# A change to a kernel

A Trainium2 kernel in Tile. Each change is traced through the code before it is run; then its result is given, and at the end why.

## The inputs

From the reference program:

~~~python
D_MODEL = 1024
BATCH = 1
SEQ = 512
DEPTH = 1
EPS = 1e-6
A_HEAD_DIM = 64
A_HEADS_PER_GROUP = 4
A_GROUPS = ((128, 1), (512, 4), (2048, 16))
A_HEADS = A_HEADS_PER_GROUP * len(A_GROUPS)
A_WIDTH = A_HEADS * A_HEAD_DIM
A_OUT = A_HEADS_PER_GROUP * A_HEAD_DIM
A_ROT_DIM = A_HEAD_DIM // 4
A_ROPE_THETA = 500000.0
B_HEADS = 8
B_NOPE = 64
B_ROPE = 32
B_QK = B_NOPE + B_ROPE
B_V = 64
B_Q_RANK = 512
B_KV_RANK = 256
B_ROPE_THETA = 10000.0
B_BLOCK = 128
B_OUT = B_HEADS * B_V
D_FF = 4 * D_MODEL
IN_A = 3 * A_WIDTH
IN_B = B_Q_RANK + B_KV_RANK + B_ROPE
IN_G = 2 * D_MODEL
IN_TOTAL = IN_A + IN_B + IN_G
CHUNK = 64
Q_BLOCK = 128
NEG_BIG = -1e30
EXP_CLIP = 60.0
D_MIX = D_MODEL
N_MIXERS = 4
GROUP_W = D_MIX // N_MIXERS
S5_CH = 16
S5_GROUPS = GROUP_W // S5_CH
S5_STATE = 64
S5_DT_MIN = 1e-3
S5_DT_MAX = 1e-1
HG_HEADS = 4
HG_DH = GROUP_W // HG_HEADS
FOX_HEADS = 4
FOX_DH = GROUP_W // FOX_HEADS
ML_HEADS = 4
ML_DH = GROUP_W // ML_HEADS
ML_CONV = 4
F32 = jnp.float32
def setup_inputs(seed=0):
    out = dict(first_inputs(seed))
    for name, value in second_inputs(seed + 1).items():
        if name != "x":
            out[name + "_2"] = value
    return out
def setup_inputs(seed=0):
    import zlib
    import numpy as np
    out = dict(_drawn_inputs(seed))
    spreads = {}
    factors = {'b_gate': 7.981,
     's5_lambda_re_2': 64.0,
     's5_c_re_2': 2.726,
     'mix_gain_2': 5.301,
     'ln_mix_pre_2': 3.481,
     'ln_mix_post_2': 4.694,
     'ln_ffn_pre_2': 4.369,
     'ln_ffn_post_2': 22.994,
     's5_b_re_2': 2.791,
     's5_b_im_2': 2.947,
     's5_c_im_2': 5.696}
    for name, (base, spread) in spreads.items():
        noise = np.random.default_rng([zlib.crc32(name.encode()), seed]).standard_normal(out[name].shape)
        drawn = base * np.exp(spread * noise) if base else spread * noise
        out[name] = jnp.asarray(drawn.astype(out[name].dtype))
    for name, factor in factors.items():
        out[name] = (out[name] * factor).astype(out[name].dtype)
    return out
~~~

## The kernel

This version passes the check below. Parts that the changes do not touch are left out, as marked.

~~~python
import math
from contextlib import ExitStack, contextmanager
import numpy as np
import concourse.bass as bass
import concourse.tile as tile
from concourse import mybir
from concourse._compat import with_exitstack
F32 = mybir.dt.float32
F32R = mybir.dt.float32r
BF16 = mybir.dt.bfloat16
U32 = mybir.dt.uint32
I32 = mybir.dt.int32
AF = mybir.ActivationFunctionType
OP = mybir.AluOpType
AX = mybir.AxisListType
D = 1024
T = 512
# ... lines 18 to 25 stand in the diff
    u = {}
    qkv = {"q": 0, "k": 768, "v": 1536}
    def rows(k0, n):
        return [128 * (k0 + i) for i in range(n)]
    for g in range(3):
        for nm in ("q", "k", "v"):
# ... lines 32 to 41 left out
    for p in range(4):
        u["uq", p] = ("mla_w_uq", rows(0, 4), heads((2 * p, 2 * p + 1), 96, 0, 64))
        u["uk", p] = ("mla_w_ukv", rows(0, 2), heads((2 * p, 2 * p + 1), 128, 0, 64))
    for m in range(16):
        u["G", m] = ("w_in", rows(0, 8), list(range(3104 + 128 * m, 3232 + 128 * m)))
    for q in range(2):
# ... lines 48 to 60 stand in the diff
    for nm, c0 in (("hi", 768), ("hg", 1024), ("fv", 1792), ("mv", 2564), ("mo", 2820)):
        c = list(range(c0, c0 + 256))
        if nm == "hi":
# ... lines 64 to 77 stand in the diff
_o = 0
for _k, (_w, _r, _c) in UNITS.items():
    UOFF[_k] = _o
    _o += 128 * len(_r) * len(_c)
WTOTAL = _o
# ... lines 83 to 94 stand in the diff
    inv = f(theta) ** (-(np.arange(half, dtype=f) * f(2.0) / f(rot)))
    ang = tok.astype(f)[:, None] * inv[None, :].astype(f)
    c, s = np.cos(ang).astype(f), np.sin(ang).astype(f)
    return np.concatenate([c, c, -s, s], axis=1)
def _consts():
# ... lines 100 to 110 left out
    ms = [np.where(o, 0.0, NEG) for o in ok]
# ... lines 112 to 128 left out
def _hmasks():
    s = np.arange(128)[:, None] % 64
    t = np.arange(64)[None, :]
    m = [s == t]
    for L in (1, 2, 4, 8, 16, 32):
        m.append((s // (2 * L) == t // (2 * L)) & ((s // L) % 2 == 0) & ((t // L) % 2 == 1))
    return np.concatenate(m, 1).astype(np.uint32)
def pack(inp):
    inp = {k: np.asarray(v) for k, v in inp.items()}
    inp = {k: (v[0] if k.endswith("_2") else v) for k, v in inp.items()}
    wp = np.empty(WTOTAL, np.float32)
    for k, (w, r, c) in UNITS.items():
# ... lines 141 to 144 left out
        cs = slice(c0, c0 + len(c)) if c == list(range(c0, c0 + len(c))) else c
        blk = np.stack([a[i:i + 128][:, cs] for i in r], 1)
        wp[o:o + n] = blk.reshape(-1)
    pv = np.zeros((128, NPV), np.float32)
# ... lines 149 to 154 stand in the diff
        o, n = P2OFF[k]
        p2[0:a.shape[0], o:o + n] = a.reshape(a.shape[0], n)
    def gn(a):
        return a.reshape((8, 2) + a.shape[1:]).transpose((1, 2, 0) + tuple(range(3, a.ndim + 1))).reshape(
# ... lines 159 to 163 left out
    put("bim", gn(inp["s5_b_im_2"]))
    put("cre", gn(inp["s5_c_re_2"].transpose(0, 2, 1)))
    put("cim", gn(inp["s5_c_im_2"].transpose(0, 2, 1)))
    put("d", np.ascontiguousarray(inp["s5_d_2"].reshape(8, 32).T))
# ... lines 168 to 184 stand in the diff
    psum = ctx.enter_context(tc.tile_pool(name="ps", bufs=1, space=bass.MemoryType.PSUM))
    dram = ctx.enter_context(tc.tile_pool(name="scr", bufs=1, space=bass.MemoryType.DRAM))
    class CTX:
        pass
    @contextmanager
    def phase(name, **bufs):
        with ExitStack() as st:
            CTX.bufs = bufs
            for a, n in (("cp", "c"), ("sp", "s"), ("up", "u")):
                setattr(CTX, a, st.enter_context(tc.tile_pool(name=f"{n}_{name}", bufs=1, reuse_waits="tile")))
            yield
    def u(nm="u", dt=F32, tag="u"):
        if tag in GLOBAL:
            return gpool.tile([128, 512], dt, name=nm, tag=tag, bufs=GLOBAL[tag])
        return CTX.up.tile([128, 512], dt, name=nm, tag=tag, bufs=CTX.bufs[tag])
    def acc():
        return psum.tile([128, 512], F32, name="acc", tag="acc", bufs=4)
    def mps():
        return psum.tile([128, 512], F32, name="mps", tag="mps", bufs=2)
    def ops():
        return psum.tile([128, 512], F32, name="ops", tag="ops", bufs=2)
    def small(n, nm="s", bufs=8, p=128):
        return CTX.sp.tile([p, n], F32, name=nm, tag=f"s{nm}", bufs=bufs)
    pv = cp.tile([128, NPV], F32, name="pv")
# ... lines 209 to 211 left out
    cst = cp.tile([128, nr], F32, name="cstt")
# ... lines 213 to 215 left out
    ident, ones, tri = (cv(n) for n in ("ident", "ones", "tri"))
    identb = cp.tile([128, 128], BF16, name="identb")
    def pvc(k, i=0, n=1):
        o, _ = PV[k]
        return pv[:, o + i:o + i + n]
    def wload(keys, pieces=1, between=None, eng=DVE):
        tiles = []
# ... lines 223 to 243 left out
    def ktiles(units, col=0, n=128):
        return [(hi[:, k, col:col + n], lo[:, k, col:col + n]) for hi, lo in units for k in range(hi.shape[1])]
    def wtile(keys, eng=DVE):
        return ktiles([wload([key], eng=eng)[0] for key in keys])
    def wrows(nm, n, eng=DVE):
        return ktiles([wload([(nm, h)], eng=eng)[0] for h in range(len(TMK[n]))], 0, n)
    def mm3(ps, w, x, first, last):
        PE.matmul(ps, lhsT=w[0], rhs=x[0], start=first, stop=False)
        PE.matmul(ps, lhsT=w[0], rhs=x[1], start=False, stop=False)
        PE.matmul(ps, lhsT=w[1], rhs=x[0], start=False, stop=last)
    def split(src, scale=None, tag="u", nm="sp"):
        hi, lo = u(nm + "h", F32R, tag=tag), u(nm + "l", F32R, tag=tag)
# ... lines 256 to 263 left out
        return next(i for i in reversed(nc.cur_bb.bb.instructions) if i.engine == engine)
    ALL = slice(0, T)
    HALF = (slice(0, 256), slice(256, 512))
    def lin(ps, w, xs, ts=ALL, ks=None):
        n = len(xs)
        for k in ks or range(n):
            mm3(ps, w[k], (xs[k][0][:, ts], xs[k][1][:, ts]), k == 0, k == n - 1)
    def lin_fm(xs, keys, eng=DVE):
        ps = acc()
        lin(ps, wtile(keys, eng), xs)
        return ps
    @contextmanager
    def in_order(engine):
        ins = nc.cur_bb.bb.instructions
        mark = ins[-1]
        yield
        start = next(k for k in reversed(range(len(ins))) if ins[k] is mark) + 1
        prev = None
        for i in [i for i in ins[start:] if i.engine == engine]:
            if prev is not None:
                tc.add_manual_dep(i, prev.name, mybir.DependencyInfo(
# ... lines 285 to 301 stand in the diff
            A, B = head[:len(head) // 2], head[len(head) // 2:]
            half = lambda i: (ops if i in spare else acc)()[:, 0:256]
# ... lines 304 to 362 stand in the diff
        def __call__(self, n=1):
            for _ in range(n):
                f = None
                while self.plan:
# ... lines 367 to 375 left out
    def lin_tm(ps, xs, pick, w, c0, n):
        K = len(xs)
        for k in range(K):
            wh, wl = w[k]
            xh, xl = pick(xs[k][0]), pick(xs[k][1])
            mm3(ps, (xh, xl), (wh[:, c0:c0 + n], wl[:, c0:c0 + n]), k == 0, k == K - 1)
    class SumSq:
        def __init__(self):
# ... lines 384 to 390 stand in the diff
                    self.seen = {(h.start, h.stop) for h in HALF}
                    ACT.activation(self.t, src, AF.Square)
                else:
                    for h in HALF:
                        self.add(src[:, h], h, eng)
            elif n not in self.seen:
# ... lines 397 to 403 stand in the diff
                else:
                    (eng or DVE).tensor_tensor(self.t[:, ts], self.t[:, ts], s, op=OP.add)
        def sums(self, picks=None, ts=ALL):
            ps = mps()
# ... lines 408 to 421 left out
    def each(steps):
        for _ in steps:
            pass
    def rsq(dst, src, n, pre=None):
        each(rsq_steps(dst, src, n, pre))
    def rsq_steps(dst, src, n, pre=None):
        m, c = dst.shape
        w = cp.tile([128, 64], F32, name="rsq", tag="rsq", bufs=3)
# ... lines 430 to 439 left out
        for last in (False, False, True):
# ... lines 441 to 453 left out
    def spread(r, n=4):
        ps = mps()
        for i in range(n):
            PE.matmul(ps[:, 128 * i:128 * i + 128], lhsT=r[:, i:i + 1].to_broadcast([128, 128]), rhs=ident,
# ... lines 458 to 550 stand in the diff
        t = small(256, "rope", 2)[0:m]
        t1 = t[:, 0:h * rot].rearrange("p (h r) -> p h r", h=h)
# ... lines 553 to 557 left out
        eng.tensor_tensor(X, t1, t2, op=OP.add)
    def tokpick(j):
        return lambda a: a[:, 128 * j:128 * j + 128]
    def mix1(new):
        H = [u("H", tag="h") for _ in range(KD)]
        ropes = CTX.cp.tile([128, nm_ - nr], F32, name="ropes")
        maskb = CTX.cp.tile([128, 768], BF16, name="maskb")
        def rp(k, i, n):
# ... lines 566 to 572 stand in the diff
                xs.append(split(H[k], pvc("norm_mix_pre", k), tag="xs", nm="x"))
        NZ = 3
        inputs(-1)
        ws = [ktiles([w]) for w in wload([("Bz", m) for m in range(NZ)], 4, inputs)]
# ... lines 577 to 582 left out
        for k in range(KD):
            for m in range(NZ):
                mm3(zp[m], ws[m][k], xs[k], k == 0, k == KD - 1)
        zs, ssz = [], [SumSq(), SumSq()]
        def zsink(m, ps):
# ... lines 588 to 602 stand in the diff
        for c in range(2):
            for j in range(4):
# ... lines 605 to 607 left out
        r2 = small(4, "r2", 1)
# ... lines 609 to 616 left out
        mix = []
        for m in range(8):
# ... lines 619 to 623 left out
            lin(pa, ktiles([ua], 128 * (m % 4)), OA)
            lin(pb, ktiles([ub], 128 * (m % 2)), OB)
            ta, tb = gates[m], gates[8 + m]
            DVE.scalar_tensor_tensor(ta, ta, 1.0, pa, op0=OP.add, op1=OP.mult)
# ... lines 628 to 636 stand in the diff
        scr = dram.tile([3, T, 8], F32, name="scr")
        kpeT = u("kpeT")[0:32]
        QKV = {g: {} for g in range(3)}
        vd = [dram.tile([T, 256], F32, name=f"vd{g}") for g in range(3)]
        def gather_v(g):
            V = QKV[g]["v"] = []
            for b in range(5 if g == 0 else 4):
# ... lines 644 to 649 left out
                if g == 0:
                    lo, hi = max(128 * b - 64, 0), min(128 * b + 64, T)
# ... lines 652 to 762 left out
        st = [small(32, "st", 3) for _ in range(3)]
        stv = [t.rearrange("p (j e) -> p j e", j=4) for t in st]
        pos = {}
        class ItemA:
            def __init__(self, g, j0, e):
                self.g, self.j0, self.e = g, j0, e
                self.step = 2 if g else 1
                self.js = range(j0, j0 + self.step)
                self.nb = len(self.blocks(j0))
                self.W = sum(x[1] for x in self.blocks(j0))
# ... lines 773 to 819 left out
            def out(self):
# ... lines 821 to 823 left out
                po = pos[g, jp].rearrange("p (j h d) -> p j h d", j=2, h=4)
                PTv = self.view(self.PT, self.nb)
                for jj, j in enumerate(self.js):
                    for a in range(2):
                        h = 2 * a + e
                        for b, (c0, w, v) in enumerate(self.blocks(j)):
                            PE.matmul(po[:, j % 2, h], lhsT=PTv[0:w, jj, a, b],
                                      rhs=QKV[g]["v"][v][0:w, 64 * h:64 * h + 64], start=(b == 0),
                                      stop=(b == self.nb - 1))
# ... lines 833 to 839 stand in the diff
                for g in range(3):
                    nc.sync.dma_start(out=s5_[:, o, :, g], in_=scr[g].rearrange(pat, i=4))
# ... lines 842 to 871 left out
            def __init__(self, p, i, e):
                self.p, self.i, self.e = p, i, e
# ... lines 874 to 906 left out
            def end(self, o):
                tp = mps()
                for i in range(4):
                    PE.transpose(tp[:, 128 * i:128 * i + 128], o[:, 128 * i:128 * i + 128], ident)
                OB.append(split(tp, nm="ob", tag="h"))
# ... lines 912 to 969 left out
        fill.plan.extend(gate(m, "g") for m in order[14:16])
# ... lines 971 to 980 stand in the diff
            layer(todo, lambda key: [key], xs, sink, first=0 if g else HEAD, carry=carry)
            lead = 1 if g + 1 < len(sizes) else 0
            layer([x for m in range(n0 + n, n0 + n + lead) for x in tiles(m)], lambda key: [key], xs, sink)
            if g < len(between):
                with ExitStack() as st:
# ... lines 986 to 1005 stand in the diff
        hid = {}
        def sink(key, ps, ts):
            m = key[1]
            if m not in hid:
                hid[m] = u("hidh", F32R, tag="hid"), u("hidl", F32R, tag="hid")
            hi, lo = (t[:, ts] for t in hid[m])
            a = u("relu")[:, ts]
            ACT.activation(a, ps, AF.Relu)
            ACT.activation(hi, a, AF.Square)
# ... lines 1015 to 1028 stand in the diff
        eng.tensor_tensor(t[0], ar, br, op=OP.mult)
        eng.tensor_tensor(t[1], ai, bi, op=OP.mult)
        eng.tensor_tensor(re, t[0], t[1], op=OP.subtract)
        eng.tensor_tensor(t[0], ar, bi, op=OP.mult)
        eng.tensor_tensor(t[1], ai, br, op=OP.mult)
        eng.tensor_tensor(im, t[0], t[1], op=OP.add)
    class S5:
        def scalars(self):
            n5 = P2OFF["gb"][0]
            self.p2 = p2 = CTX.cp.tile([128, n5], F32, name="p2")
# ... lines 1039 to 1189 left out
    def mix2(carry, old, new, s5):
        o2, ow = P2OFF["gb"][0], P2OFF["wglu"][0]
        p2, wglu = CTX.cp.tile([128, ow - o2], F32, name="p2b"), u("wglu")
# ... lines 1193 to 1196 left out
        hm = u("hm", U32)[:, 0:448]
# ... lines 1198 to 1203 left out
        pre = carry[1]
        pre.rows()
        xs, rt, RX = pre.xs, pre.r, pre.R
        first = {}
        def first_sink(key, ps, ts):
            if key not in first:
                first[key] = u(key[0])
            DVE.tensor_tensor(first[key][:, ts], ps, RX[:, ts], op=OP.mult)
        layer([(nm, m) for nm in ("s5u", "hf", "hq") for m in range(2)], lambda key: [key], xs, first_sink,
              first=HEAD, carry=carry)
        rh = CTX.cp.tile([128, 4], F32, name="rh2")
# ... lines 1215 to 1223 stand in the diff
            w, ps = wtile([(nm, m)], eng), acc()
            lin(ps, w, xs, ks=range(0, 4))
            yield
# ... lines 1227 to 1229 left out
        def tm(nm, sink, n=256, eng=DVE):
# ... lines 1231 to 1237 left out
        plan = fill.plan
# ... lines 1239 to 1242 left out
        def two(nm, tag="u"):
# ... lines 1244 to 1316 left out
            DVE.tensor_scalar(hg_, pvc("mix_gain_2", 0, 2), 0.5, None, op0=OP.mult)
# ... lines 1318 to 1365 left out
                end = CTX.sp.tile([128, 4], F32, name="end", tag="end", bufs=3)[:, 0:n]
# ... lines 1367 to 1375 left out
        _, HV = two("hv", "g")
# ... lines 1377 to 1431 left out
            def sink(m, ps):
                z, y = u("cz", tag="g"), u("cy", tag="g")
                DVE.tensor_tensor(z, ps, RX, op=OP.mult)
                cw = lambda i: pc("conv")[:, 4 * (2 * half + m) + i:4 * (2 * half + m) + i + 1]
                ACT.activation(y, z, AF.Copy, scale=cw(3))
                for d in range(1, 4):
                    DVE.scalar_tensor_tensor(y[:, d:T], z[:, 0:T - d], cw(3 - d), y[:, d:T], op0=OP.mult, op1=OP.add)
                ACT.activation(z, y, AF.Tanh, scale=0.5)
                DVE.scalar_tensor_tensor(y, z, 1.0, y, op0=OP.add, op1=OP.mult)
                lst.append(y)
# ... lines 1442 to 1458 left out
            def sink(m, ps):
                for e in range(2):
                    h = 2 * m + e
                    rr = slice(64 * e, 64 * e + 64)
                    t = u("f" + nm, tag="g")
                    POOL.memset(t[64:97], 0.0)
                    DVE.scalar_tensor_tensor(t[0:64], ps[rr], sc, RX[rr], op0=OP.mult, op1=OP.mult)
                    ACT.activation(t[r1:r1 + 1], Frow[32 * h:32 * h + 1], AF.Copy, scale=sg)
                    POOL.memset(t[r2:r2 + 1], 1.0)
                    fqk[nm, h] = t
# ... lines 1469 to 1566 left out
        class Headnorm:
            def __init__(self, O, mul, extra, gi, nm):
                self.O, self.mul, self.extra, self.gi = O, mul, extra, gi
                self.res = [(u(nm + "h", F32R), u(nm + "l", F32R)) for _ in range(2)]
            def part(self, i):
                O = self.O[i]
# ... lines 1573 to 1585 left out
            def end(self, i):
                tp = mps()
                for a in range(2):
                    for j in range(2):
                        PE.transpose(tp[:, 256 * a + 128 * j:256 * a + 128 * j + 128],
                                     self.O[i][:, 256 * j + 128 * a:256 * j + 128 * a + 128], ident)
                for a in range(2):
                    g = pvc("mix_gain_2", self.gi + a)
                    hi, lo = (x[:, HALF[i]] for x in self.res[a])
                    src = tp[:, 256 * a:256 * a + 256]
                    ACT.activation(hi, src, AF.Copy, scale=g)
                    DVE.scalar_tensor_tensor(lo, src, g, hi.bitcast(F32), op0=OP.mult, op1=OP.subtract)
# ... lines 1598 to 1702 left out
        po = [ops(), ops()]
# ... lines 1704 to 1727 left out
        HO, _ = two("ho", "h")
# ... lines 1729 to 1739 left out
        MO, _ = two("mo")
# ... lines 1741 to 1765 left out
        ND = Headnorm(MO, lambda o, i: DVE.scalar_tensor_tensor(o, SOt[i], 1.0, o, op0=OP.add, op1=OP.mult),
                      half, 6, "yd")
# ... lines 1768 to 1787 stand in the diff
            if n == 4:
                ND.part(0)
                ND.part(1)
# ... lines 1791 to 1805 left out
    def ffn2(carry, old, new):
        pre = carry[1]
        pre.rows()
        R = pre.R
        hid, sil = {}, {}
        def sink(key, ps, ts):
            nm, m = key
            if nm == "gate":
                if m not in sil:
                    sil[m] = u("sil")
                a = sil[m][:, ts]
                DVE.tensor_tensor(a, ps, R[:, ts], op=OP.mult)
                ACT.activation(a, a, AF.Silu)
                return
            if m not in hid:
                hid[m] = u("hidh", F32R, tag="g"), u("hidl", F32R, tag="g")
            hi, lo = (t[:, ts] for t in hid[m])
            a = sil[m][:, ts]
# ... lines 1824 to 1833 stand in the diff
    with phase("f1", u=3, hid=14, s5=6):
        carry = ffn1(carry, hd[0], hd[1], s5)
    with phase("m2", u=19):
        carry = mix2(carry, hd[1], hd[2], s5)
    with phase("f2", u=6):
        ffn2(carry, hd[2], out)
def kernel(**inputs):
    import concourse.bacc as bacc
    from concourse.bass_utils import run_bass_kernel_spmd
    arrays = pack(inputs)
# ... lines 1844 to 1852 stand in the diff
~~~

## The check

Each version is built for the chip and then run in the instruction-level simulator with its race detector on. The run must end, and the outputs must be finite and agree with the reference within bounds. A version can fail by a data race, a semaphore race, a deadlock, NaN or inf, wrong values, a read of memory that it has not written, or a refusal by the build. The simulator fills memory that was never written with NaN and refuses most reads of bytes that still belong to an earlier tile. Tile gives a tile its slot at its first write; tiles of one tag take their slots in the order in which the code first writes them, while other ready work may be reordered; a deadlock over slots is found when the kernel is built.

## Change 1, to the kernel above

~~~diff
--- before.py
+++ after.py
@@ -18,8 +18,8 @@
 KD = D // 128
 EPS = 1e-6
 NEG = -1e30
-FF1 = (6, 6, 5, 5, 5, 5)
-FF2 = (8, 8, 6)
+FF1 = (6, 6, 6, 6, 4, 4)
+FF2 = (8, 6, 4, 4)
 TMK = {256: ((0, 4), (4, 4)), 268: ((0, 3), (3, 3), (6, 2)), 288: ((0, 3), (3, 3), (6, 2)),
        384: ((0, 2), (2, 2)), 512: ((0, 2),)}
 def _units():
@@ -48,13 +48,22 @@
         u["oa", q] = ("w_o_a", rows(0, 2), list(range(512 * q, 512 * q + 512)))
     for q in range(4):
         u["ob", q] = ("w_o_b", rows(0, 4), list(range(256 * q, 256 * q + 256)))
-    for m in range(8):
-        u["out", m] = ("w_out", rows(0, 8), list(range(128 * m, 128 * m + 128)))
+    def output(nm, w, ks):
+        for f in range(2):
+            for i in range(0, len(ks), 2):
+                u[nm, f, i // 2] = (w, [128 * k for k in ks[i:i + 2]], list(range(512 * f, 512 * f + 512)))
+    def grouped(nm, w, sizes):
+        for g, n in enumerate(sizes):
+            k0 = sum(sizes[:g])
+            if g + 1 < len(sizes):
+                output((nm, g), w, range(k0, k0 + n))
+            else:
+                for k in range(n):
+                    u[(nm, g), k] = (w, rows(k0 + k, 1), list(range(D)))
+    output("out", "w_out", range(8))
     for m in range(32):
         u["ff1", m] = ("w_ff1", rows(0, 8), list(range(128 * m, 128 * m + 128)))
-    for m in range(8):
-        for g, n in enumerate(FF1):
-            u["ff2", m, g] = ("w_ff2", rows(sum(FF1[:g]), n), list(range(128 * m, 128 * m + 128)))
+    grouped("ff2", "w_ff2", FF1)
     for nm, c0 in (("s5u", 0), ("hq", 256), ("hf", 512), ("fq", 1280), ("fk", 1536), ("mq", 2052), ("mk", 2308)):
         for m in range(2):
             u[nm, m] = ("w_in_2", rows(0, 8), list(range(c0 + 128 * m, c0 + 128 * m + 128)))
@@ -64,14 +73,11 @@
             c += list(range(2048, 2052)) + list(range(3076, 3084))
         for h, (k0, n) in enumerate(TMK[len(c)]):
             u[nm, h] = ("w_in_2", rows(k0, n), c)
-    for m in range(8):
-        u["out2", m] = ("w_out_2", rows(0, 4) + rows(6, 2) + rows(4, 2), list(range(128 * m, 128 * m + 128)))
+    output("out2", "w_out_2", (0, 1, 2, 3, 6, 7, 4, 5))
     for m in range(22):
         u["gate", m] = ("w_ffn_gate_2", rows(0, 8), list(range(128 * m, 128 * m + 128)))
         u["up", m] = ("w_ffn_up_2", rows(0, 8), list(range(128 * m, 128 * m + 128)))
-    for m in range(8):
-        for g, n in enumerate(FF2):
-            u["down", m, g] = ("w_ffn_down_2", rows(sum(FF2[:g]), n), list(range(128 * m, 128 * m + 128)))
+    grouped("down", "w_ffn_down_2", FF2)
     return u
 UNITS = _units()
 UOFF = {}
@@ -83,12 +89,12 @@
 PV = {}
 _n = 0
 for _k, _c in (("norm_mix_pre", 8), ("b_gate", 16), ("mla_q_norm", 4), ("mla_kv_norm", 2),
-               ("norm_mix_post", 8), ("norm_mlp_pre", 8), ("norm_mlp_post", 8),
-               ("mix_gain_2", 8), ("ln_mix_pre_2", 8), ("ln_mix_post_2", 8), ("ln_ffn_pre_2", 8),
-               ("ln_ffn_post_2", 8), ("hgrn_lb_logits_2", 2)):
+               ("norm_mlp_pre", 8), ("mix_gain_2", 8), ("ln_mix_pre_2", 8), ("ln_ffn_pre_2", 8),
+               ("hgrn_lb_logits_2", 2)):
     PV[_k] = (_n, _c)
     _n += _c
 NPV = _n
+GV = ("norm_mix_post", "norm_mlp_post", "ln_mix_post_2", "ln_ffn_post_2")
 def _rope(tok, theta, rot):
     half = rot // 2
     f = np.float32
@@ -149,6 +155,7 @@
     for k, (o, n) in PV.items():
         pv[:, o:o + n] = inp[k].reshape(n, 128).T
     xT = np.ascontiguousarray(inp["x"].reshape(T, KD, 128).transpose(2, 1, 0))
+    gv = np.ascontiguousarray(np.broadcast_to(np.concatenate([inp[k] for k in GV])[None, :], (128, len(GV) * D)))
     cst = np.concatenate([CONSTS[k] for k in COFF], 1)
     p2 = np.zeros((128, NP2), np.float32)
     def put(k, a):
@@ -168,17 +175,14 @@
     put("gb", np.broadcast_to(inp["gate_bias_2"][None, :], (128, 12)))
     put("conv", inp["mlstm_conv_w_2"].reshape(4, 4, 128).transpose(2, 1, 0))
     put("wglu", inp["s5_w_glu_2"].reshape(2, 128, 256).transpose(1, 0, 2))
-    return {"xT": xT, "wp": wp, "pv": pv, "cst": np.ascontiguousarray(cst), "p2": p2, "hm": _hmasks()}
+    return {"xT": xT, "xt": np.ascontiguousarray(inp["x"].reshape(T, D)), "gv": gv, "wp": wp, "pv": pv, "cst": np.ascontiguousarray(cst), "p2": p2, "hm": _hmasks()}
 @with_exitstack
 def program(ctx: ExitStack, tc: tile.TileContext, A, out):
     nc = tc.nc
     PE, ACT, DVE, POOL = nc.tensor, nc.scalar, nc.vector, nc.gpsimd
     GLOBAL = {"xs": 16, "h": 8, "g": 18}
     WB = (3, 5)
-    WEAVE = (12, 3)
-    LAST = 5
-    LASTP = (0, 3, 6)
-    HEAD, TAIL = 6, 3
+    HEAD = 6
     cp = ctx.enter_context(tc.tile_pool(name="cst", bufs=1))
     wpool = ctx.enter_context(tc.tile_pool(name="w", bufs=1))
     gpool = ctx.enter_context(tc.tile_pool(name="glob", bufs=1))
@@ -285,17 +289,17 @@
                     mybir.DependencyClass.NoSync, mybir.DependencyReason.DATA), reason="in order")
             prev = i
     def woven(steps, hooks):
-        with in_order(mybir.EngineType.PE):
-            for i, st in enumerate(steps):
-                st()
-                if i + 1 in hooks:
-                    hooks[i + 1]()
-            for i in sorted(hooks):
-                if i > len(steps):
-                    hooks[i]()
-    def layer(ms, keys, xs, sink, first=0, carry=None, last=0, post=None, nxt=None, ahead=(), late=None):
+        for i, st in enumerate(steps):
+            st()
+            for f in hooks.get(i + 1, ()):
+                f()
+        for i in sorted(hooks):
+            if i > len(steps):
+                for f in hooks[i]:
+                    f()
+    def layer(ms, keys, xs, sink, first=0, carry=None):
         n = len(xs)
-        head, body, tail = ms[:first], ms[first:len(ms) - last], ms[len(ms) - last:]
+        head, body = ms[:first], ms[first:]
         mm = lambda ps, w, k, ts: lambda: mm3(ps, w[k], (xs[k][0][:, ts], xs[k][1][:, ts]), k == 0, k == n - 1)
         if head:
             before, pre = carry
@@ -304,59 +308,49 @@
             spare = (4, 5, 10, 11)
             with in_order(mybir.EngineType.PE):
                 ps, ws = {}, {}
-                def run(ms, h, fresh, steps, hooks):
+                def run(ms, h, fresh, hooks):
                     for m in ms:
                         if fresh:
                             ws[m] = wtile(keys(m))
                         ps[m, h] = half(len(ps))
-                    for i, (k, m) in enumerate(steps):
-                        mm(ps[m, h], ws[m], k, HALF[h])()
-                        if i + 1 in hooks:
-                            hooks[i + 1]()
-                    for i in sorted(hooks):
-                        if i > len(steps):
-                            hooks[i]()
+                    woven([mm(ps[m, h], ws[m], k, HALF[h]) for m in ms for k in range(n)], hooks)
                 def sinks(ms, h):
                     for m in ms:
                         sink(m, ps[m, h], HALF[h])
-                by_k = lambda ms: [(k, m) for k in range(n) for m in ms]
-                by_m = lambda ms: [(k, m) for m in ms for k in range(n)]
-                run(A, 0, True, by_k(A), {22: lambda: before.spread(HALF[1])})
-                if not pre.R:
-                    before.apply(HALF[1], pre)
-                    sinks(A, 0)
-                    run(B, 0, True, by_m(B), {})
+                rows = lambda h: [lambda: pre.spread(h)] if pre.R else []
+                turns = {18 + 2 * b: [f] for b, f in enumerate(pre.turns(before, 1))}
+                run(A, 0, True, {12: rows(0), **turns})
+                sinks(A, 0)
+                run(B, 0, True, {})
+                sinks(B, 0)
+                run(B, 1, False, {12: rows(1)})
+                sinks(B, 1)
+                run(A, 1, True, {})
+                sinks(A, 1)
+        for m in body:
+            sink(m, lin_fm(xs, keys(m)), ALL)
+    def by_token(ps, xs, ws, j, ks, n):
+        t = slice(128 * j, 128 * j + 128)
+        return [lambda k=k: mm3(ps, (xs[k][0][:, t], xs[k][1][:, t]), ws[k], k == 0, k == n - 1) for k in ks]
+    def output(nm, xs, post, nxt, ahead=None, late=None):
+        n = len(xs)
+        post.gains()
+        with in_order(mybir.EngineType.PE):
+            for f in range(2):
+                if f == 0 and ahead is not None:
+                    ws, pss = ahead
+                    late()
+                    ks = range(n - 2, n)
                 else:
-                    run(B[:1], 0, True, by_m(B[:1]), {})
-                    before.apply(HALF[1], pre, pre.sums(HALF[0]), WEAVE[1])
-                    run(B[1:], 0, True, by_m(B[1:]), {10: lambda: pre.spread(HALF[0])})
-                sinks(head if pre.R else B, 0)
-                run(B, 1, False, by_k(B), {})
-                if not pre.R:
-                    sinks(B, 1)
-                run(A, 1, True, by_m(A), {3: lambda: each(pre.sums(HALF[1])), 13: lambda: pre.spread(HALF[1])}
-                    if pre.R else {})
-                sinks(head if pre.R else A, 1)
-        if late is not None:
-            late()
-        for i, m in enumerate(body):
-            if i < len(ahead):
-                ps, w = ahead[i]
-                lin(ps, w, xs, ks=range(n - 2, n))
-            else:
-                ps = lin_fm(xs, keys(m))
-            sink(m, ps, ALL)
-        if tail:
-            ws = {m: wtile(keys(m)) for m in tail}
-            pss = {m: (acc if i < 4 else ops)() for i, m in enumerate(tail)}
-            for m in tail:
-                lin(pss[m][:, HALF[0]], ws[m], xs, HALF[0])
-                sink(m, pss[m][:, HALF[0]], HALF[0])
-            woven([mm(pss[m][:, HALF[1]], ws[m], k, HALF[1]) for m in tail for k in range(n)],
-                  {6: lambda: each(post.sums(HALF[0])), 15: lambda: post.spread(HALF[0])})
-            for m in tail:
-                sink(m, pss[m][:, HALF[1]], HALF[1])
-            post.apply(HALF[0], nxt, post.sums(HALF[1]), WEAVE[0] if nxt else 16)
+                    ws = ktiles([wload([(nm, f, i)])[0] for i in range(n // 2)], 0, 512)
+                    pss, ks = None, range(n)
+                for j in range(4):
+                    ps = pss[j] if pss else acc()
+                    turn = {3 + b: [t] for b, t in enumerate(nxt.turns(post, 0))} if f and j == 3 else {}
+                    woven(by_token(ps, xs, ws, j, ks, n), turn)
+                    post.sink(j, f, ps)
+                    if f:
+                        post.done(j, nxt)
     class Fill:
         def __init__(self, lag=1):
             self.plan, self.later = [], [None] * lag
@@ -384,7 +378,7 @@
             self.t, self.seen, self.extra = None, set(), {}
         def add(self, src, ts=ALL, eng=None, keep=False):
             if self.t is None:
-                self.t = gpool.tile([128, 512], F32, name="ss", tag="ss", bufs=3)
+                self.t = gpool.tile([128, 512], F32, name="ss", tag="ss", bufs=2)
             n = (ts.start, ts.stop)
             if n == (0, T):
                 if not self.seen:
@@ -397,7 +391,7 @@
                 self.seen.add(n)
                 ACT.activation(self.t[:, ts], src, AF.Square)
             else:
-                s = gpool.tile([128, 256], F32, name="sq", tag="sq", bufs=4)
+                s = gpool.tile([128, 256], F32, name="sq", tag="sq", bufs=2)
                 ACT.activation(s, src, AF.Square)
                 if keep:
                     self.extra.setdefault(ts.start, []).append(s)
@@ -458,93 +452,90 @@
                       start=True, stop=True)
         return ps
     class Post:
-        def __init__(self, gk, old, new, pre=None):
-            self.gk, self.old, self.new, self.pre, self.ss = gk, old, new, pre, SumSq()
-            self.ys = [u("y", tag="h") for _ in range(8)]
-        def sink(self, m, ps, ts, part=None):
-            y = self.ys[m][:, ts]
-            if part is None:
+        def __init__(self, gk, old, new, tag):
+            self.gk, self.old, self.new, self.tag = gk, old, new, tag
+            self.ys = [[u("y", tag="h") for _ in range(2)] for _ in range(4)]
+            small_ = lambda nm, n: cp.tile([128, n], F32, name=nm, tag=nm, bufs=2)
+            self.ms, self.r = small_("mspost", 8), small_("rpost", 4)
+            self.pre = None
+            self.hs = {}
+        def scaled(self, pre):
+            p2 = cp.tile([128, 4], F32, name="rpost2", tag="rpost2", bufs=2)
+            DVE.tensor_tensor(p2, pre, pre, op=OP.mult)
+            self.pre = pre, p2
+        def gains(self):
+            self.g = [u("gain", tag=self.tag) for _ in range(2)]
+            for f in range(2):
+                o = D * GV.index(self.gk) + 512 * f
+                nc.sync.dma_start(out=self.g[f], in_=A["gv"][:, o:o + 512])
+        def part(self, g, j, f, ps):
+            y = self.ys[j][f]
+            if g == 0:
                 ACT.copy(y, ps)
             else:
-                DVE.tensor_tensor(y, ps, part, op=OP.add)
-            self.ss.add(ps if part is None else y, ts, POOL, keep=(m == 7))
-        def sums(self, ts):
-            j0, n = ts.start // 128, (ts.stop - ts.start) // 128
-            self.r = r = cp.tile([128, 4], F32, name="rpost", tag="rpost", bufs=4)[:, 0:n]
-            sums = self.ss.sums(ts=ts)
-            if self.pre is None:
-                yield from rsq_steps(r, sums, D)
+                DVE.tensor_tensor(y, ps, y, op=OP.add)
+        def sink(self, j, f, ps, part=False):
+            y = self.ys[j][f]
+            if part:
+                DVE.tensor_tensor(y, ps, y, op=OP.add)
+            src = y if part else ps
+            square(src, self.ms[:, 2 * j + f:2 * j + f + 1])
+            DVE.tensor_tensor(y, src, self.g[f], op=OP.mult)
+        def load(self, j):
+            self.hs[j] = gpool.tile([128, D], F32, name="hr", tag="hr", bufs=2)
+            nc.sync.dma_start(out=self.hs[j], in_=self.old[128 * j:128 * j + 128])
+        def done(self, j, nxt):
+            self.load(j)
+            if nxt is None:
+                js = {1: (0, 1), 2: (2,), 3: (3,)}.get(j, ())
             else:
-                p = self.pre[:, j0:j0 + n]
-                q = cp.tile([128, 4], F32, name="rpost2", tag="rpost2", bufs=2)[:, 0:n]
-                DVE.scalar_tensor_tensor(q, p, 1.0 / D, p, op0=OP.mult, op1=OP.mult)
-                yield from rsq_steps(r, sums, D, (p, q))
-        def spread(self, ts):
-            self.R = spread(self.r, 2)[:, 0:256]
-        def apply(self, ts, nxt, steps=(), at=0):
-            ys, hs = [y[:, ts] for y in self.ys], self.residual(ts)
-            todo = []
-            for m in range(10):
-                if m < 8:
-                    todo.append(lambda m=m: DVE.tensor_tensor(ys[m], ys[m], self.R, op=OP.mult))
-                if 1 <= m < 9:
-                    todo.append(lambda m=m: self.add(m - 1, ts, ys[m - 1], hs[m - 1], nxt))
-                if m >= 2 and nxt is not None:
-                    todo.append(lambda m=m: nxt.low(self.ys[m - 2], m - 2, ts))
-            steps = iter(steps)
-            with in_order(mybir.EngineType.DVE):
-                for i, f in enumerate(todo):
-                    f()
-                    if i >= at:
-                        next(steps, None)
-                each(steps)
-            if nxt is not None and ts.start:
-                for m in range(8):
-                    nc.sync.dma_start(out=self.new[:, m, :], in_=self.ys[m])
-        def residual(self, ts):
-            hs = []
-            for m in (0, 4):
-                h = gpool.tile([128, 4, 256], F32, name="hr", tag="hr", bufs=2)
-                nc.sync.dma_start(out=h, in_=self.old[:, m:m + 4, ts])
-                hs += [h[:, i] for i in range(4)]
-            return hs
-        def finish(self, ts):
-            ys, hs = [y[:, ts] for y in self.ys], self.residual(ts)
-            for m in range(8):
-                ACT.activation(ys[m], ys[m], AF.Copy, scale=pvc(self.gk, m))
-            self.spread(ts)
-            R = gpool.tile([128, 256], F32, name="sq", tag="sq", bufs=4)
-            ACT.copy(R, self.R)
-            for m in range(8):
-                eng, r = (POOL, R) if m in LASTP else (DVE, self.R)
-                eng.tensor_tensor(ys[m], ys[m], r, op=OP.mult)
-                eng.tensor_tensor(ys[m], ys[m], hs[m], op=OP.add)
-                nc.sync.dma_start(out=self.new[:, m, ts], in_=ys[m])
-        def add(self, m, ts, y, h, nxt):
-            DVE.scalar_tensor_tensor(y, y, pvc(self.gk, m), h, op0=OP.mult, op1=OP.add)
-            if nxt is not None:
-                nxt.high(self.ys[m], m, ts)
-            else:
-                nc.sync.dma_start(out=self.new[:, m, ts], in_=y)
+                js = {1: (0, 1), 3: (2, 3)}.get(j, ())
+            if js:
+                c = slice(js[0], js[-1] + 1)
+                rsq(self.r[:, c], both(self.ms, c), 1, self.pre and tuple(p[:, c] for p in self.pre))
+            for i in js:
+                for f in range(2):
+                    y = self.ys[i][f]
+                    DVE.scalar_tensor_tensor(y, y, self.r[:, i:i + 1], self.hs[i][:, 512 * f:512 * f + 512],
+                                             op0=OP.mult, op1=OP.add)
+                    if nxt is not None:
+                        square(y, nxt.ms[:, 2 * i + f:2 * i + f + 1])
+                    nc.sync.dma_start(out=self.new[128 * i:128 * i + 128, 512 * f:512 * f + 512], in_=y)
+    def square(src, dst):
+        junk = gpool.tile([128, 512], F32, name="junk", tag="junk", bufs=1)
+        ACT.activation(junk, src, AF.Square, scale=D ** -0.5, accum_out=dst)
+    def both(ms, c):
+        t = cp.tile([128, 4], F32, name="msum", tag="msum", bufs=3)[:, 0:c.stop - c.start]
+        v = ms.rearrange("p (j f) -> p j f", f=2)[:, c]
+        DVE.tensor_tensor(t, v[:, :, 0], v[:, :, 1], op=OP.add)
+        return t
     class Pre:
         def __init__(self, gk):
-            self.gk, self.ss = gk, SumSq()
+            self.gk = gk
             self.xs = [(u("xh", F32R, tag="xs"), u("xl", F32R, tag="xs")) for _ in range(KD)]
+            self.ms = cp.tile([128, 8], F32, name="mspre", tag="mspre", bufs=2)
             self.r = cp.tile([128, 4], F32, name=f"r_{gk}")
             self.R = None
-        def high(self, h, k, ts):
-            ACT.activation(self.xs[k][0][:, ts], h[:, ts], AF.Copy, scale=pvc(self.gk, k))
-            self.ss.add(h[:, ts], ts, POOL, keep=(k >= 7))
-        def low(self, h, k, ts):
-            hi, lo = self.xs[k]
-            DVE.scalar_tensor_tensor(lo[:, ts], h[:, ts], pvc(self.gk, k), hi.bitcast(F32)[:, ts],
-                                     op0=OP.mult, op1=OP.subtract)
+        def turns(self, post, h):
+            def piece(b):
+                tp = mps()
+                for k in (2 * b, 2 * b + 1):
+                    for j in (0, 1):
+                        o = 256 * (k % 2) + 128 * j
+                        PE.transpose(tp[:, o:o + 128], post.ys[2 * h + j][k // 4][:, 128 * (k % 4):128 * (k % 4) + 128],
+                                     ident)
+                for k in (2 * b, 2 * b + 1):
+                    hi, lo = (x[:, HALF[h]] for x in self.xs[k])
+                    src, g = tp[:, 256 * (k % 2):256 * (k % 2) + 256], pvc(self.gk, k)
+                    ACT.activation(hi, src, AF.Copy, scale=g)
+                    DVE.scalar_tensor_tensor(lo, src, g, hi.bitcast(F32), op0=OP.mult, op1=OP.subtract)
+            return [lambda b=b: piece(b) for b in range(4)]
         def rows(self):
             self.R = u("R")
-        def sums(self, ts):
-            yield from rsq_steps(self.r[:, ts.start // 128:ts.stop // 128], self.ss.sums(ts=ts), D)
-        def spread(self, ts):
-            ACT.copy(self.R[:, ts], spread(self.r[:, ts.start // 128:ts.stop // 128], 2)[:, 0:256])
+        def spread(self, h):
+            c = slice(2 * h, 2 * h + 2)
+            rsq(self.r[:, c], both(self.ms, c), 1)
+            ACT.copy(self.R[:, HALF[h]], spread(self.r[:, c], 2)[:, 0:256])
     def rope(X, tab, rot, eng):
         m, h = X.shape[0:2]
         half = rot // 2
@@ -566,7 +557,6 @@
             o = COFF[k][0] - nr + i * n
             return ropes[:, o:o + n]
         xs = []
-        ssx = SumSq()
         def inputs(p):
             for k in range(2 * p + 1, min(2 * p + 3, KD)) if p >= 0 else (0,):
                 nc.sync.dma_start(out=H[k], in_=A["xT"][:, k, :])
@@ -588,15 +578,19 @@
             sc = pvc("mla_q_norm", m) if m < 4 else pvc("mla_kv_norm", m - 4)
             zs.append(split(ps, sc, nm="z", tag="z"))
             ssz[m // 4].add(ps)
+        msx = CTX.cp.tile([128, 8], F32, name="msx")
         with tc.issue_after(last(mybir.EngineType.Activation)):
-            for k in range(KD):
-                ssx.add(H[k])
+            for j in range(4):
+                xj = gpool.tile([128, D], F32, name="hr", tag="hr", bufs=2)
+                nc.sync.dma_start(out=xj, in_=A["xt"][128 * j:128 * j + 128])
+                for f in range(2):
+                    square(xj[:, 512 * f:512 * f + 512], msx[:, 2 * j + f:2 * j + f + 1])
         for m in range(NZ):
             zsink(m, zp[m])
         for m in range(NZ, 6):
             zsink(m, lin_fm(xs, [("Bz", m)]))
         r_tm = CTX.cp.tile([128, 4], F32, name="r_tm")
-        rsq(r_tm, ssx.sums(), D)
+        rsq(r_tm, both(msx, slice(0, 4)), 1)
         RX = u("RX")
         ACT.copy(RX, spread(r_tm))
         zps = mps()
@@ -628,9 +622,9 @@
             DVE.scalar_tensor_tensor(tb, tb, 1.0, pb, op0=OP.add, op1=OP.mult)
             POOL.tensor_tensor(ta, ta, tb, op=OP.add)
             mix.append(split(ta, 0.5, tag="g", nm="mx"))
-        po = Post("norm_mix_post", A["xT"], new)
+        po = Post("norm_mix_post", A["xt"], new, "u")
         pre = Pre("norm_mlp_pre")
-        layer(list(range(8)), lambda m: [("out", m)], mix, po.sink, last=TAIL, post=po, nxt=pre)
+        output("out", mix, po, pre)
         return po, pre
     def mixers1(xs, zs, r_tm, rho, RX, rp, maskb):
         fill = Fill(2)
@@ -833,7 +827,7 @@
                 if e and self.js[-1] % 2:
                     (ACT.copy if jp else DVE.tensor_copy)(OG[g, jp], pos[g, jp])
         def weights_a():
-            half_unit = lambda nm: gpool.tile([128, 256], F32, name=nm, tag="sq", bufs=4)
+            half_unit = lambda nm: gpool.tile([128, 256], F32, name=nm, tag="sq", bufs=2)
             sn, cw = half_unit("sn")[:, 0:192], half_unit("cw")
             s5_ = sn.rearrange("p (o i g e) -> p o i g e", o=2, i=4, g=3)
             for o, pat in enumerate(("(i p) e -> p i e", "(p i) e -> p i e")):
@@ -971,10 +965,9 @@
         while fill.plan:
             fill()
         return gates, OA, OB
-    def groups(sizes, tiles, xs, sink, carry, down, hid, post, nxt, between=()):
+    def groups(sizes, tiles, xs, sink, carry, nm, hid, post, nxt, between=()):
         n0 = 0
         lead = 0
-        part = add_part(post)
         for g, n in enumerate(sizes):
             ms = list(range(n0, n0 + n))
             todo = [x for m in ms[lead:] for x in tiles(m)]
@@ -986,20 +979,34 @@
                     for e in (mybir.EngineType.Pool, mybir.EngineType.DVE, mybir.EngineType.Activation):
                         st.enter_context(tc.issue_after(last(e)))
                     between[g]()
-            final = g == len(sizes) - 1
-            layer(list(range(8)), lambda m: [down(m, g)], [hid[m] for m in ms],
-                  lambda m, ps, ts: part(g, final, m, ps, ts), last=(TAIL if nxt else LAST) if final else 0, post=post, nxt=nxt)
+            hs = [hid[m] for m in ms]
+            if g + 1 < len(sizes):
+                for f in range(2):
+                    ws = ktiles([wload([((nm, g), f, i)])[0] for i in range(n // 2)], 0, 512)
+                    for j in range(4):
+                        ps = acc()
+                        woven(by_token(ps, hs, ws, j, range(n), n), {})
+                        post.part(g, j, f, ps)
+            else:
+                post.gains()
+                wk = [wload([((nm, g), k)])[0] for k in range(n)]
+                ws = [ktiles(wk, 512 * f, 512) for f in range(2)]
+                with in_order(mybir.EngineType.PE):
+                    for j in range(4):
+                        pss = acc(), acc()
+                        steps = [by_token(pss[f], hs, ws[f], j, range(n), n) for f in range(2)]
+                        if nxt is None and j == 3:
+                            woven(steps[0], {})
+                            post.sink(j, 0, pss[0], True)
+                            woven(steps[1], {})
+                            post.sink(j, 1, pss[1], True)
+                        else:
+                            turn = {3 + b: [t] for b, t in enumerate(nxt.turns(post, 0))} if j == 3 else {}
+                            woven([st for pair in zip(*steps) for st in pair], turn)
+                            for f in range(2):
+                                post.sink(j, f, pss[f], True)
+                        post.done(j, nxt)
             n0 += n
-    def add_part(po):
-        def sink(g, last, m, ps, ts):
-            y = po.ys[m][:, ts]
-            if g == 0:
-                ACT.copy(y, ps)
-            elif not last:
-                DVE.tensor_tensor(y, ps, y, op=OP.add)
-            else:
-                po.sink(m, ps, ts, part=y)
-        return sink
     def ffn1(carry, old, new, s5):
         r2 = cp.tile([128, 4], F32, name="r2f")
         pre = carry[1]
@@ -1015,14 +1022,15 @@
             POOL.tensor_tensor(a, a, a, op=OP.mult)
             DVE.tensor_tensor(lo, a, hi.bitcast(F32), op=OP.subtract)
         def stats():
-            DVE.tensor_scalar(r2, pre.ss.sums(), 1.0 / D, EPS, op0=OP.mult, op1=OP.add)
+            DVE.tensor_scalar(r2, both(pre.ms, slice(0, 4)), EPS, None, op0=OP.add)
             DVE.reciprocal(r2, r2)
+            po.scaled(r2)
             s5.scalars()
         maps = [s5.maps(hb) for hb in range(2)]
         step = lambda *ms: lambda: [next(m, None) for m in ms]
-        po = Post("norm_mlp_post", old, new, r2)
+        po = Post("norm_mlp_post", old, new, "hid")
         nxt = Pre("ln_mix_pre_2")
-        groups(FF1, lambda m: [("ff1", m)], pre.xs, sink, carry, lambda m, g: ("ff2", m, g), hid, po, nxt,
+        groups(FF1, lambda m: [("ff1", m)], pre.xs, sink, carry, "ff2", hid, po, nxt,
                [stats, step(maps[0]), step(*maps), step(maps[1]), s5.tables])
         return po, nxt
     def cmul(re, im, ar, ai, br, bi, t, eng=POOL):
@@ -1215,9 +1223,8 @@
         DVE.tensor_scalar(rh, rt, 0.5, None, op0=OP.mult)
         with in_order(mybir.EngineType.PE):
             Y, NC, ahead = mixers2(xs, rt, rh, RX, first, s5, p2, pc, wglu, causal, hm, one256)
-        po, nxt = Post("ln_mix_post_2", old, new), Pre("ln_ffn_pre_2")
-        layer(list(range(8)), lambda m: [("out2", m)], Y, po.sink, ahead=ahead, late=lambda: NC.end(1),
-              last=TAIL, post=po, nxt=nxt)
+        po, nxt = Post("ln_mix_post_2", old, new, "u"), Pre("ln_ffn_pre_2")
+        output("out2", Y, po, nxt, ahead, lambda: NC.end(1))
         return po, nxt
     def mixers2(xs, rt, rh, RX, first, s5, p2, pc, wglu, causal, hm, one256):
         def fm(nm, m, sink, eng=DVE):
@@ -1768,20 +1775,22 @@
         FO, FOj = two("fo", "h")
         NC = Headnorm(FO, None, None, 4, "yc")
         Y = YA + NB.res + ND.res + NC.res
-        ahead = []
-        def out_ahead(m):
-            w, ps = wtile([("out2", m)]), acc()
-            ahead.append((ps, w))
-            for ks in ((0, 1, 2), (3, 4, 5)):
-                lin(ps, w, Y, ks=ks)
-                yield
+        ahead = [], []
+        def out_ahead():
+            ws, pss = ahead
+            ws += ktiles([wload([("out2", 0, i)])[0] for i in range(4)], 0, 512)
+            for j in range(4):
+                pss.append(acc())
+                for ks in ((0, 1, 2), (3, 4, 5)):
+                    woven(by_token(pss[j], Y, ws, j, ks, 8), {})
+                    yield
         items = [(i, h) for i in (0, 1, 3, 2) for h in range(4)]
         P, PT, cpo, cfl = {}, {}, {}, {}
         for n in range(len(items) + 4):
             if n < len(items):
                 c_scores(*items[n], P, cfl)
             elif n == len(items):
-                plan.extend(out_ahead(m) for m in range(4))
+                plan.append(out_ahead())
             fill(1 if n < 4 or n >= len(items) else 0)
             if 3 <= n < len(items) + 3:
                 c_turn(*items[n - 3], P, PT)
@@ -1824,10 +1833,10 @@
             DVE.tensor_tensor(a, a, ps, op=OP.mult)
             ACT.copy(hi, a)
             DVE.tensor_tensor(lo, a, hi.bitcast(F32), op=OP.subtract)
-        po = Post("ln_ffn_post_2", old, new, pre.r)
-        groups(FF2, lambda m: [("gate", m), ("up", m)], pre.xs, sink, carry, lambda m, g: ("down", m, g), hid, po, None)
-        po.finish(HALF[1])
-    hd = [dram.tile([128, KD, T], F32, name=f"hd{i}") for i in range(3)]
+        po = Post("ln_ffn_post_2", old, new, "u")
+        groups(FF2, lambda m: [("gate", m), ("up", m)], pre.xs, sink, carry, "down", hid, po, None,
+               [lambda: po.scaled(pre.r)])
+    hd = [dram.tile([T, D], F32, name=f"hd{i}") for i in range(3)]
     with phase("m1", u=9, z=12):
         carry = mix1(hd[0])
     s5 = S5()
@@ -1844,9 +1853,9 @@
     nc = bacc.Bacc("TRN2", target_bir_lowering=False, num_devices=1)
     aps = {n: nc.dram_tensor(f"in_{n}_dram", a.shape, mybir.dt.from_np(a.dtype), kind="ExternalInput").ap()
            for n, a in arrays.items()}
-    o = nc.dram_tensor("out_0_dram", (128, KD, T), F32, kind="ExternalOutput").ap()
+    o = nc.dram_tensor("out_0_dram", (T, D), F32, kind="ExternalOutput").ap()
     with tile.TileContext(nc, schedule_with_timeline_sim=True) as tc:
         program(tc, aps, o)
     r = run_bass_kernel_spmd(nc, [{f"in_{n}_dram": a for n, a in arrays.items()}], core_ids=[0])
     got = r.results[0]["out_0_dram"]
-    return np.ascontiguousarray(got.transpose(2, 1, 0).reshape(1, T, D))
+    return np.ascontiguousarray(got.reshape(1, T, D))
~~~

### Trace

1. Hunks in order.
   - FF1/FF2: group sizes become (6,6,6,6,4,4) and (8,6,4,4), summing to 32 and 22.
   - Units: "out", "out2" are repacked as (nm, f, i), two k-blocks by 512 columns. ff2/down get ((nm, g), f, i), with the last group ((nm, g), k) by 1024.
   - PV/GV/pack: four gains move from `pv` to a broadcast `gv`; `xt` is token-major x.
   - `WEAVE`, `LAST`, `LASTP` and `TAIL` go; `HEAD` stays 6.
   - `woven` loses its own `in_order`; hooks become lists.
   - `layer`: the tail is dropped and the head part has a new order of runs and sinks.
   - `output`, `by_token`: token-major output, PSUM `acc`.
   - SumSq: tag "ss" 3 to 2, "sq" 4 to 2.
   - Post/Pre: rewritten; tags "h", "hr" (2), "junk" (1), `mspost`, `mspre`, `rpost`.
   - mix1: `msx` from `xt`. `weights_a`: "sq" 2.
   - `groups`, ffn1, mix2, mixers2, ffn2: callers of the above. hd and out become [T, D].

2. Weights. `output` holds `n // 2` = 4 units per f, each 2 x 512 = 1024 columns, the size of the old 8 x 128 units. Middle groups of 6 or 8 hold 3 or 4 units; last groups hold 4 units of 1 x 1024. Inside `wload` the lines are left out; `WB = (3, 5)` suggests five resident pairs, and at most four are needed together. Keys match: `grouped` writes `output((nm, g), ...)`, so `u[(nm, g), f, i // 2]`, and the reader asks `((nm, g), f, i)`. All even sizes divide into pairs.

3. Is the K order of out2 still that of Y? Units use (0,1,2,3,6,7,4,5), and `Y = YA + NB.res + ND.res + NC.res` is the matching list. In `output`, `ks = range(n - 2, n)` finishes k = 6, 7 after `late()`, and `out_ahead` did 0..5 for four `acc` tiles, which fills the four slots. For f = 1 `acc()` reuses slots released by `post.sink(j, 0, ...)`. Order of first writes agrees.

4. Does "hr" with two slots lock up? With nxt, `done(0)` loads hs[0], `done(1)` loads hs[1] and uses both, `done(2)` and `done(3)` take the slots again. Without nxt, j = 1 uses (0, 1), j = 2 uses 2, j = 3 uses 3. Two slots suffice each time. In mix1 the four `xj` rows rotate through the same two, each consumed by two `square` calls.

5. Do the transposes read finished rows? `nxt.turns(post, 0)` runs at f = 1, j = 3 and reads `post.ys[0]`, `post.ys[1]`, completed in `done(1)`. The next head calls `pre.turns(before, 1)` at steps 18, 20, 22 and 24 of 24, reading ys[2], ys[3], completed in `done(3)`. xs half 1 is first used by `run(B, 1, ...)`, after that. Each piece fills one `mps` bank of 512 floats and drains it on ACT and DVE, with Tile tracking the dependences.

6. Tag "h" has 8 slots and a Post has 8 ys. In ffn1 the new ys are first written by `post.part(0, ...)`, issued after the head layer whose turns read the old ys. In mix1, OA/OB are consumed by the gate loop before the first y write. No cycle shows.

7. Tag space. "hid" has 14: the 6-groups use 12 plus 2 lead; at the end 8 plus 2 gains. "g" has 18: 16 plus 2 lead. In m2, Y's parts hold 12 "u" tiles, `YA`'s being in "g", and two gains make 14 of 19. SBUF: hr stays 4 KiB per slot, junk adds 2 KiB, ss loses 2 KiB, sq loses 2 KiB. Growth is small.

8. Scaling. `square` uses `scale=D ** -0.5` with `accum_out`, giving a mean directly, so `rsq(..., 1)` has n = 1. For ffn1, r2 = 1/(mean + eps), the square of the row scale, which suits relu squared; `scaled` keeps p and p*p, where the old q carried 1/D with n = D. The inner lines of `rsq_steps` are left out; the two forms are consistent.

9. Now the head in `layer`. Formerly, with `pre.R` set, sinks ran as `sinks(head, 0)` and, after both half-1 runs, `sinks(head, 1)`, in head order. Now the order for every caller is A0, B0, B1, A1, with `sinks(B, 1)` before `run(A, 1, True, {})` and `sinks(A, 1)`. Does any sink depend on another key's sink?
   - mix2: `first_sink` writes `first[key]` from its own ps and RX. Independent.
   - ffn1: each key is one m; its sink uses its own ps. Independent.
   - ffn2: the key list is `[("gate", m), ("up", m)]`, and the up sink takes `a = sil[m][:, ts]`, written by the gate sink. Dependent.

10. Run ffn2's head by hand. g = 0, n = 8, lead = 0, `first=HEAD` = 6, so head = gate0, up0, gate1, up1, gate2, up2. `A, B = head[:3], head[3:]`: A = gate0, up0, gate1; B = up1, gate2, up2.
    - sinks(A, 0): sil[0] columns 0:256 written and used by up0; sil[1] columns 0:256 written.
    - sinks(B, 0): up1 reads sil[1] 0:256, valid; gate2 then up2, valid.
    - sinks(B, 1): up1 with ts = 256:512 runs `DVE.tensor_tensor(a, a, ps, op=OP.mult)` on sil[1][:, 256:512].
    - sinks(A, 1): only here does gate1 write sil[1][:, 256:512].

11. Could something else have filled those columns? `sil[m] = u("sil")` is a new tile in phase f2, its slot given at the gate1 half-0 write, and the only writer of its columns 256:512, besides up1's own in-place multiply, is the gate sink with ts of half 1. Tile derives dependences from trace order, so the later gate write is ordered after the read, not before it. The read therefore finds bytes that this tile has not written: either an earlier tile's leftovers or NaN fill. This holds on every schedule. The split is odd (three keys per side) and HEAD is 6, so the pair (gate1, up1) always straddles A and B.

12. Remaining places. `turn` in `groups` evaluates `nxt.turns` only when j == 3 and nxt is set, so None is never dereferenced. `po.scaled(pre.r)` in ffn2 comes after both `spread` calls have filled pre.r. `gains` DMAs write whole [128, 512] tiles before their DVE reads. The output shape (T, D) matches row-wise stores.

13. Weighing: slots, banks and shapes close on the printed lines; the one certain fault is up1's half-1 read of sil[1] before gate1's half-1 sink. The forecast is that the build goes through and the simulator stops in the last phase at a read of unwritten or foreign bytes. NaN is the less likely label.

Verdict before the run: it reads memory that it has not written, or goes out of bounds (chance of passing: 4 in 100).

### Result

The version read memory that it had not written, or went out of bounds.

~~~text
RuntimeError: Attempt to read data for sbuf tensor sil_11161 (id: 1438) accessed memory that's potentially conflicting with
  - ydl_10117 (line 203, id: 1262)
  - ych_10122 (line 203, id: 1267)
~~~

## Trying a fix

Steps 10 and 11 found this: `sil_11161` is most likely `sil[1]`, whose columns 256:512 the up1 sink reads before gate1 fills them. The conflicting `ydl_10117` and `ych_10122` are earlier Headnorm tiles. Half 1 must sink A before B, as half 0 does.

~~~diff
--- before.py
+++ after.py
@@ -325,7 +325,7 @@
                 sinks(B, 0)
                 run(B, 1, False, {12: rows(1)})
-                sinks(B, 1)
                 run(A, 1, True, {})
                 sinks(A, 1)
+                sinks(B, 1)
         for m in body:
             sink(m, lin_fm(xs, keys(m)), ALL)
~~~

The gate1 sink now writes its half before the up1 sink reads it. B's three half-1 sums stay live through A's run: indices 6 to 9 take the four `acc` slots, and 10 and 11 the two `ops` slots, all free by then. The sinks of ffn1 and mix2 are independent, so their new order is harmless. The remaining risk is a fault in the down groups or final stores, which the stopped run may not have reached. Chance of passing: 87 in 100.

The patched version passed the check.

In the simulator, the run confirms that sinking A before B in half 1 cures the fault; it was not run on a chip. The patch keeps the change's B-then-A runs. It gives up, for every caller, the earlier placing of `sinks(B, 1)`, though the independent sinks of ffn1 and mix2 did not need that. The pass also answers the forecast's doubt about the down groups and final stores.

## Why change 1 failed

The deciding rule is the stated check: most reads of bytes that still belong to an earlier tile are refused, as this `tensor_tensor`'s was. The old kernel had the same split, but with `pre.R` set it sank half 1 through `sinks(head if pre.R else A, 1)`, gate1 before up1. By the code, a chip's values would be wrong too: up1 would multiply stale bytes into `hid` (not run).

The trace in hindsight. Steps 9 to 11 decided it, and they hold: the B-before-A half-1 sinks, the three-and-three split, and the gate sink as the only writer of columns 256:512 besides up1's own in-place multiply. Step 7's "Growth is small" does not follow from its own figures: junk adds 2 KiB while ss and sq lose 2 KiB each, a net loss of 2 KiB. Step 2 guessed at resident weight pairs from `WB = (3, 5)`, step 7 relied on the unprinted `YA`, and step 8 on the left-out body of `rsq_steps`; the pass of the patched version shows, for the simulator alone, that none of these makes it fail. The message also settles step 11's alternative: leftovers, not untouched fill. The trace named no second fault.

To carry over. When a change reorders the sinks of a layer split into two halves of keys, check each sink that reads another key's result, here up reading gate's `sil`, for every column half, including pairs that straddle the split.
